# A change to a kernel

A Trainium2 kernel in raw Bass. Each change is traced through the code before it is run; then its result is given, and at the end why.

## The inputs

From the reference program:

~~~python
D_MODEL = 1024
BATCH = 1
SEQ = 512
DEPTH = 1
CTX_LEN = 256
GRID_W = 64
D_MIX = D_MODEL
D_ATTN = D_MIX // 2
D_CONV = D_MIX - D_ATTN
HEAD_DIM = 64
N_Q_HEADS = D_ATTN // HEAD_DIM
N_KV_HEADS = 2
GROUP = N_Q_HEADS // N_KV_HEADS
ROPE_AXIS_DIM = HEAD_DIM // 2
ROPE_THETA = 10000.0
Q_BLOCK = 128
CONV_WIDTH = 31
CONV_PAD = (CONV_WIDTH - 1) // 2
EPS = 1e-6
Q_LO, Q_HI = 0, D_ATTN
K_LO, K_HI = Q_HI, Q_HI + N_KV_HEADS * HEAD_DIM
V_LO, V_HI = K_HI, K_HI + N_KV_HEADS * HEAD_DIM
ZA_LO, ZA_HI = V_HI, V_HI + D_ATTN
GLU_LO, GLU_HI = ZA_HI, ZA_HI + 2 * D_CONV
ZC_LO, ZC_HI = GLU_HI, GLU_HI + D_CONV
D_IN = ZC_HI
N_MIXERS = 2
MIX_WIDTH = 3 * D_MODEL // 4
MEM_WIDTH = D_MODEL - MIX_WIDTH
MEM_HEADS = 4
MEM_HEAD_DIM = MEM_WIDTH // MEM_HEADS
MEM_TOKENS = 256
RWKV_HEADS = MIX_WIDTH // HEAD_DIM
DECAY_LORA = 64
ICLR_LORA = 64
GATE_LORA = 128
RWKV_COLS = 3 * MIX_WIDTH + DECAY_LORA + ICLR_LORA + GATE_LORA
RWKV_IN = RWKV_COLS + MEM_WIDTH
D_FF = 4 * D_MODEL
def setup_inputs(seed=0):
    out = dict(first_inputs(seed))
    for name, value in second_inputs(seed + 1).items():
        if name != "x":
            out[name + "_2"] = value
    return out
def setup_inputs(seed=0):
    import zlib
    import numpy as np
    out = dict(_drawn_inputs(seed))
    spreads = {}
    factors = {'ctx': 3.117,
     'b_mod': 2.964,
     'q_norm_w': 8.0,
     'k_norm_w': 8.0,
     'conv_b': 7.034,
     'conv_ln_w': 3.613,
     'conv_ln_b': 8.0,
     'b_pw': 5.864,
     'mem_norm_g_2': 8.0,
     'mem_q_norm_g_2': 8.0,
     'mem_k_norm_g_2': 8.0,
     'rw_w2_2': 4.837,
     'rw_a0_2': 3.578,
     'rw_k_k_2': 11.239,
     'rw_lnx_g_2': 11.696,
     'rw_lnx_b_2': 55.264,
     'norm_ffn_g_2': 3.637,
     'rw_r_k_2': 3.107}
    for name, (base, spread) in spreads.items():
        noise = np.random.default_rng([zlib.crc32(name.encode()), seed]).standard_normal(out[name].shape)
        drawn = base * np.exp(spread * noise) if base else spread * noise
        out[name] = jnp.asarray(drawn.astype(out[name].dtype))
    for name, factor in factors.items():
        out[name] = (out[name] * factor).astype(out[name].dtype)
    return out
~~~

## The kernel

This version passes the check below. Parts that the changes do not touch are left out, as marked.

~~~python
from contextlib import ExitStack
import numpy as np
import concourse.bass as bass
from concourse import mybir
F32 = mybir.dt.float32
F32R = mybir.dt.float32r
ALU = mybir.AluOpType
ACT = mybir.ActivationFunctionType
AX = mybir.AxisListType.X
P = 128
D = 1024
DK = D // P
S = 512
SC = 256
SM = 256
DH = 64
NQ = 4
CK = 4
TAPS = 31
PAD = (TAPS - 1) // 2
SKEYS = SC + S
KT = SKEYS // P
# ... lines 23 to 42 left out
SBUF_AT, SBUF_WORDS = 4128, 57344
QT = S // P
STEPS = NQ * QT
MUNITS = 2 * 2 * (S // P)
MU_CHAIN = 2 * len(LEVELS)
# ... lines 48 to 53 stand in the diff
IN_TAPS = [0] + [4, 5] * 3 + [4] + [8, 9, 6, 4, 4, 4, 3] + [4] * 5 + [5, 3]
LATE_TAPS = CK * TAPS - sum(IN_TAPS)
assert 0 < LATE_TAPS <= TAPS
AMID_TAPS = 2
BESIDE_ATTENTION = {n: ("gate_m", 2 * n, 2 * n + 2) for n in range(DK // 2)}
BESIDE_ATTENTION.update({5: ("gate_t", 0, DK), 7: ("cmean", 0, 2), 8: ("cmean", 2, CK), 10: ("cvar", 0, 2),
                         11: ("cvar", 2, CK)})
BESIDE_ATTENTION.update({15 + n: (f"pw{n}", 0, CK) for n in range(CK)})
VEC = [("norm_w", 8), ("b_shift", 8), ("b_scale", 8), ("b_gate", 8), ("qn", 1), ("kn", 1),
       ("conv_b", 4), ("ln_w", 4), ("ln_b", 4), ("b_pw", 4), ("conv_w", 4 * TAPS), ("mu", 20),
       ("w0", 6), ("a0", 6), ("k_k", 6), ("k_a", 6), ("r_k", 6), ("lnx_g", 6), ("lnx_b", 6),
       ("g_mix", 8), ("g_ffn", 8), ("g_mem", 8), ("mqn", 1), ("mkn", 1), ("cc", 16)]
AT = {}
_n = 0
for _k, _w in VEC:
    AT[_k] = _n
# ... lines 70 to 75 left out
TAB = [("cos", S), ("sin", S), ("reset", S), ("rot", P), ("heads", P), ("ones", P), ("ident", P),
# ... lines 77 to 83 left out
BLOCKS = (["kmem0", "kmem1"]
          + [f"shift{k}" for k in range(DK)] + [f"scale{k}" for k in range(DK)] + ["vmem0", "vmem1"]
          + [f"{x}{i}" for i in range(CK) for x in "ag"]
          + ["k", "v"] + [f"q{j}" for j in range(NQ)] + [f"zc{i}" for i in range(CK)]
          + [f"za{j}" for j in range(NQ)] + [f"gate{k}" for k in range(DK)] + ["pw0", "pw1"]
# ... lines 89 to 108 left out
assert len(BESIDE_CHAIN) == len(CHAIN) and MU_CHAIN + len(CHAIN) + 4 == MUNITS + MAHEAD + 1
# ... lines 110 to 115 left out
QZ_BLOCKS = [f"q{j}" for j in range(NQ)] + [f"zc{i}" for i in range(CK)] + [f"za{j}" for j in range(NQ)]
def psum_order():
# ... lines 118 to 122 left out
    for i in range(CK):
        add(f"a{i}", f"g{i}")
    add("kx", "kc", "hs2", "rot0", "hs3", "vx", "v_lo")
    for n, x in enumerate(QZ_BLOCKS):
# ... lines 127 to 129 left out
        elif n <= NQ:
            add(f"hs{3 + n}", f"rot{n}")
    for u in range(STEPS + VALUE_LAG):
        if u < STEPS:
            for h in range(2):
                o.append((f"s{u}_{h}", 2, 2 * h))
        t, v = u - TURN_LAG, u - VALUE_LAG
        for h in range(2):
            if 0 <= t < STEPS:
                for x in range(2):
                    o.append((f"pt{t}_{h}_{x}", 1, 4 + x))
            if h == 0 and v >= 0 and v % QT == 0:
                o.append((f"o{v // QT}", 1, 6))
        if u in BESIDE_ATTENTION and BESIDE_ATTENTION[u][1] == 0:
            o.append((BESIDE_ATTENTION[u][0], 1, 7))
    add(*(f"out{m}" for m in range(DK)), "h1_sum", "wdad", "gd")
    side = [0]
    def aside(*names):
        for n in names:
            o.append((n, 1, side_banks[0][side[0] % len(side_banks[0])]))
            side[0] += 1
    side_banks = [(4, 5)]
    def memory_unit(i):
# ... lines 153 to 157 left out
        if v >= 0 and v % 8 == 0:
            o.append((f"mo{v // 8}", 1, 7))
    add(*(f"{x}_0" for x in "kwArv"), "kks_0", "bon_0", *(f"{x}_1" for x in "wAkr"), "kks_1")
    for p in range(NP):
# ... lines 162 to 185 left out
        o.append((f"gr_{p}", 2, 2))
        o.append((f"f_{p}", 2, 0))
        o.append((f"yu_{p}", 2, 4 if final else 6))
        if final:
            side_banks[0] = (6, 3)
        for n in CHAIN:
            o.append((f"h_{p}_{n}", 1, n % 2))
            if n == CHAIN[0]:
                o.append((f"yh_{p}", 1, 2))
# ... lines 195 to 203 left out
    for n, x in enumerate(("gm", "gv", "gg")):
        memory_unit(MU_CHAIN + len(CHAIN) + n)
        o.append((f"{x}_{NP - 1}", 1, n % 2))
# ... lines 207 to 221 left out
def psum_plan():
    last, fulls, frees, at, plan = [None] * 8, [0] * 8, [0] * 8, 0, {}
    for name, n, pinned in psum_order():
# ... lines 225 to 227 left out
        before = []
        for b in range(here, here + n):
            if last[b] is not None and last[b] not in before:
                before.append(last[b])
            last[b] = name
        assert name not in plan, name
        plan[name] = (here, n, fulls[here], frees[here], before)
        at = here + n
    return plan
def last_product(block):
    for g in ("shift", "scale", "gate"):
# ... lines 239 to 242 left out
def build(nc, small, tables, xT, ctxT, memT, weights, saved, outT):
    plan = psum_plan()
    with ExitStack() as ctx:
        room = [SBUF_AT]
        placed = {}
        def sb(name, *shape):
            words = int(np.prod(shape[1:]))
            placed[name] = room[0]
            t = nc.alloc_sbuf_tensor_at(name, list(shape), F32, offset=4 * room[0])
            room[0] += -(-words // 8) * 8
            assert room[0] <= SBUF_WORDS
            return t
        def over(name, base, at, *shape):
            return nc.alloc_sbuf_tensor_at(name, list(shape), F32R, offset=4 * (placed[base] + at))
        def sem(name):
            return ctx.enter_context(nc.semaphore(name))
        ring = sb("ring", P, RING, D)
        X = sb("residual", P, DK, S)
        U = sb("normed", P, DK, S)
        CAT = sb("mixed", P, DK, S)
        TB = sb("tables_sb", P, NTAB)
        SV = sb("small_sb", P, NSMALL)
        KVM = sb("memory_keys_values", P, (2 + MT) * SM)
        KMEM = KVM[:, 0:2 * SM].rearrange("p (a b) -> p a b", a=2)
        VMEM = KVM[:, 2 * SM:].rearrange("p (a b) -> p a b", a=MT)
        SG = sb("sigmoids", P, 2, S)
        HS = sb("head_squares", P, 2, S)
        HR = sb("head_rstd", P, 2, S)
        RS = sb("rstd", P, 2, S)
        QW = sb("weighted", P, S)
        T12 = sb("t1_t2", P, 2, S)
        T1, T2 = T12[:, 0, :], T12[:, 1, :]
        MOD = sb("mod_cols", P, 3, DK, 2)
        SMALLT = sb("small_temps", P, 112)
        SILU = sb("silu_cols", P, DK * GROUP_COLS)
        WORKW = 22656
        work = sb("work", P, WORKW)
        psum = ctx.enter_context(nc.psum_tensor("psum", [P, 8 * S], F32))
        def region(at, *shape):
            n = int(np.prod(shape))
            v = work[:, at:at + n]
            assert at + n <= WORKW
# ... lines 285 to 290 left out
        CV = region(4 * S, CK, S)
        MEM = region(8 * S, DK, SM)
        CTX = region(12 * S, DK, SC)
        PT = region(8 * S, TURNED, SKEYS)
        at = 16 * S
        GLU = region(at, CK, S + 2 * PAD); at += CK * (S + 2 * PAD)
        QD = region(at, NQ, S)
        SQ1 = region(at, DK, S)
        NORMED = U[:].rearrange("p a b -> p (a b)")
        PR = [NORMED[:, n * SKEYS:(n + 1) * SKEYS] for n in range(PROBS - 1)]
        PR.append(region(at + NQ * S, SKEYS)); at += 2 * NQ * S
        KTT = region(at, SKEYS); at += SKEYS
        VT = region(at, KT, P); at += SKEYS
        ZC = region(at, CK, S); at += CK * S
        ZA = region(at, NQ, S); at += NQ * S
        CT = region(at, S); at += S
        MODROW = [T1, region(at, S)]
        at = 0
# ... lines 309 to 312 left out
        AR.append(region(at, 2, NC, C)); at += 2 * S
# ... lines 314 to 320 left out
        at = half + 6 * S
# ... lines 322 to 330 left out
        NT, Y, MAK, MRK = map(heads_first, (NT, Y, MAK, MRK))
        TK, TV = map(pairs_first, (TK, TV))
# ... lines 333 to 341 left out
        WH.append(over("out_weights_high", "work", 0, P, 2, D))
        WL.append(over("out_weights_low", "work", 16 * S, P, 2, D))
        WH.append(over("pair_weights_high", "ring", 2 * D, P, 2, D))
        WL.append(over("pair_weights_low", "ring", 4 * D, P, 2, D))
        WH.append(over("weights_high", "work", 2 * FH_TILES * S, P, 2, D))
        WL.append(over("weights_low", "work", 2 * FH_TILES * S + 2 * D, P, 2, D))
# ... lines 348 to 355 left out
        assert half + DK * S <= 2 * FH_TILES * S and 2 * FH_TILES * S + 4 * D <= WORKW
# ... lines 357 to 360 left out
        def tab(name):
            return TB[:, TAT[name][0]:TAT[name][0] + TAT[name][1]]
        def mask(name, *times):
            m = tab(name)
            for _ in times:
                m = m[:, None]
            return m.to_broadcast([P, *times, C])
        def rows(half):
            return slice(half * DH, (half + 1) * DH)
# ... lines 370 to 373 left out
        def by_parity(name):
            return bank(name).rearrange("p (q n) -> p q n", q=PARITIES)
        NEG = SMALLT[:, 0:12]
        KA1 = SMALLT[:, 12:18]
        MU1 = SMALLT[:, 18:38]
# ... lines 379 to 385 stand in the diff
        slot = [sem(f"slot_loaded{i}") for i in range(RING)]
        tables_in, small_in, mem_in, x_in, ctx_in = map(
            sem, ("tables_in", "small_in", "mem_in", "x_in", "ctx_in"))
        x_saved = sem("residual_saved")
        token_tables_in = sem("token_tables_in")
        mod_block_used = sem("mod_block_used")
        squares, rstd, normed = sem("squares_ready"), sem("rstd_ready"), sem("normed_ready")
        res_squares, tiles_summed = sem("residual_squares_ready"), sem("squares_summed_over_tiles")
        c_exp, c_den, c_sig, c_ready = map(sem, ("c_exp", "c_den", "c_sigmoid", "c_silu_ready"))
        mod_ready = sem("modulation_ready")
        consts_ready = sem("derived_columns_ready")
        sig_exp, sig_den, sig_out = map(sem, ("sigmoid_exp", "sigmoid_denominator", "sigmoid_ready"))
        head_sq, head_rs = sem("head_squares_ready"), sem("head_rstd_ready")
# ... lines 399 to 404 stand in the diff
        low_used = sem("tanh_placed")
        scan_done, exps_done = sem("log_decays_ready"), sem("decays_ready")
        kk_sq, kk_rs, bonus_in = sem("kk_squares"), sem("kk_rstd"), sem("bonus_in")
        ab_ready = sem("a_and_b_ready")
        gt_ready = sem("transitions_ready")
        kd_ready, r_ready, key_step, gn_done = map(sem, ("decayed_keys_ready", "r_ready", "key_step", "gn_done"))
        x_first = sem("inverse_started")
        gn_sq, gn_rs = sem("gn_squares"), sem("gn_rstd")
        w_high, w_low, half_used = map(sem, ("weights_high_ready", "weights_low_ready", "first_down_block_used"))
        cat_high, cat_low = sem("mixed_high_ready"), sem("mixed_low_ready")
        out_high, out_low = sem("gated_high_ready"), sem("gated_low_ready")
        u_high, u_low = sem("normed_high_ready"), sem("normed_low_ready")
        h_relu, h_high, h_low = map(sem, ("hidden_relu", "hidden_high_ready", "hidden_low_ready"))
        out_stored = sem("out_stored")
        act_step, vec_step = sem("act_step"), sem("vec_step")
        def bank(name, w=None, rows=slice(0, P)):
            b, n = plan[name][:2]
# ... lines 422 to 427 stand in the diff
            return free[plan[name][0]], plan[name][3]
        def group(q):
            return sum(q >= SPLIT_AT[n] for n in ("out0", "wdad", "mix0"))
        def split_used(q):
            name = SPLIT[q]
# ... lines 433 to 439 left out
        def full_inc(ins, name):
            ins.then_inc(full[plan[name][0]], 1)
        def free_inc(ins, name):
            ins.then_inc(free[plan[name][0]], 1)
        sigmoids = ([(f"g{i}", True, is_free(f"a{i}")) for i in range(CK)]
                    + [(f"zc{i}", False, is_free(f"zc{i}")) for i in range(CK)]
                    + [(f"za{j}", False, is_free(f"za{j}")) for j in range(NQ)]
                    + [(f"conv{i}", False, (conv_act, i + 1)) for i in range(CK)]
# ... lines 448 to 450 left out
        for n, (name, frees, _) in enumerate(sigmoids):
            kept += not frees
            sig_at[name] = (n, is_free(name) if frees else (sig_exp, kept))
        heads = ([("kmem0", is_free("kmem0")), ("kmem1", is_free("kmem1")), ("kx", (k_ready, 1)),
                  ("kc", is_free("kc"))] + [(f"q{j}", (q_ready, j + 1)) for j in range(NQ)]
# ... lines 456 to 506 left out
        def _(pe):
            order = iter(psum_order())
            def take(name, w=None, rows=slice(0, P)):
                assert next(order)[0] == name, name
                for before in plan[name][4]:
                    pe.wait_ge(*is_free(before))
                return bank(name, w, rows)
# ... lines 514 to 544 left out
            def in_product(block_name, name, each=None):
                full_inc(split_product(block_name, take(name), lambda k: UH[:, k, :], lambda k: UL[:, k, :],
                                       each=each), name)
            def one(name, stationary, moving, w=S):
                full_inc(pe.matmul(take(name, w), stationary, moving, start=True, stop=True), name)
            def head_sums(n, w=S):
                pe.wait_ge(head_sq, n + 1)
                one(f"hs{n}", tab("heads"), HS[:, n % 2, 0:w], w)
            def rotate(n, name):
                pe.wait_ge(*is_free(name))
                one(f"rot{n}", tab("rot"), QW[:])
            def modulation(g, lo, hi):
                if lo == 0:
                    outs[g] = take(f"{g}_m")
                for k in range(lo, hi):
                    wt = loaded(f"{g}{k}")
                    for half in range(2):
# ... lines 562 to 564 left out
                        if k >= DK - 2:
                            full_inc(ins, f"{g}_m")
                    if k < DK - 2:
                        ins.then_inc(mod_block_used, 1)
            def modulation_turn(g, rows):
                pe.wait_ge(*is_free(f"{g}_m"))
                out = take(f"{g}_t", 2 * DK)
                for k in range(DK // 2):
                    last = pe.matmul(out[:, 4 * k:4 * k + 4], rows[:, k * P:(k + 1) * P], tab("pick"), start=True, stop=True)
                full_inc(last, f"{g}_t")
# ... lines 575 to 579 left out
            sum_over("ctx_sum", lambda k: SQ[:, k, SM:SM + SC], DK, SC)
# ... lines 581 to 588 left out
            one("x_sum", tab("ones"), SQ[:, 0, :])
# ... lines 590 to 592 left out
            out = take("vmem")
# ... lines 594 to 599 left out
            full_inc(last, "vmem")
            def modulated_tile(n, k):
                pe.wait_ge(u_low, n + 1)
            for i in range(CK):
# ... lines 604 to 607 left out
            project("k", "kc", lambda k: CTX[:, k, :], SC)
            head_sums(2)
            rotate(0, "kx")
            head_sums(3, SC)
            in_product("v", "vx")
            wt = loaded("v")
            out = take("v_lo", SC)
            for t in range(SC // P):
# ... lines 616 to 618 left out
            full_inc(last, "v_lo")
            for n, x in enumerate(QZ_BLOCKS):
                in_product(x, x)
                if n == 0:
                    pe.wait_ge(*is_free("vx"))
                    out = take("v_hi")
                    for t in range(S // P):
                        last = pe.transpose(out[:, t * P:(t + 1) * P], RS[:, 0, t * P:(t + 1) * P], tab("ident"))
                    full_inc(last, "v_hi")
                elif n <= NQ:
                    head_sums(3 + n)
                    rotate(n, f"q{n - 1}")
            def turn(name, tiles, src):
                out = take(name, tiles * P)
                for t in range(tiles):
                    last = pe.transpose(out[:, t * P:(t + 1) * P], src[:, t * P:(t + 1) * P], tab("ident"))
                full_inc(last, name)
            def beside_attention(i):
                name, lo, hi = BESIDE_ATTENTION.get(i, (None, 0, 0))
                if name is None:
                    return
                if name == "gate_m":
                    modulation("gate", lo, hi)
                    return
                if name == "gate_t":
                    modulation_turn("gate", MODROW[0])
                    return
                if lo == 0:
                    outs["beside"] = take(name)
                if name[:2] == "pw":
                    n = int(name[2])
                    wt = loaded(f"pw{n // 2}")
                for k in range(lo, hi):
                    if name == "cmean":
                        pe.wait_ge(conv_out, CK if k == CK - 1 else CK - 1)
                        weight, src = tab("ones"), CV[:, k, :]
                    elif name == "cvar":
                        pe.wait_ge(conv_sq, 1)
                        weight, src = tab("ones"), SQ[:, k, :]
                    else:
                        pe.wait_ge(conv_act, k + 1)
                        at = (n % 2 * CK + k) * P
                        weight, src = wt[:, at:at + P], CV[:, k, :]
                    ins = pe.matmul(outs["beside"], weight, src, start=k == 0, stop=k == CK - 1)
                if hi == CK:
                    full_inc(ins, name)
# ... lines 665 to 667 left out
            def score_pair(u):
                j, qt = divmod(u, QT)
                pe.wait_ge(q_ready, j + 1)
                s = [take(f"s{u}_{h}") for h in range(2)]
                for lo, hi in ((0, S), (S, SKEYS)):
                    for h in range(2):
                        rows = slice(h * DH, (h + 1) * DH)
                        ins = pe.matmul(s[h][:, lo:hi], QD[rows, j, qt * P:(qt + 1) * P], KTT[rows, lo:hi],
                                        start=True, stop=True)
# ... lines 677 to 686 stand in the diff
                    pe.wait_ge(*is_free(f"pt{v}_1_{x}"))
                for t in range(KT):
                    for h in range(2):
                        last = pe.matmul(o[h * DH:(h + 1) * DH, qt * P:(qt + 1) * P],
                                         VT[:, t, h * DH:(h + 1) * DH],
                                         PT[:, (2 * v + h) % TURNED, t * P:(t + 1) * P],
                                         start=t == 0, stop=t == KT - 1)
                        if qt == QT - 1 and t == KT - 1:
                            full_inc(last, f"o{j}")
            for u in range(STEPS + VALUE_LAG):
                if u < STEPS:
                    score_pair(u)
                t, v = u - TURN_LAG, u - VALUE_LAG
                if 0 <= t < STEPS:
                    turn_probs(t, 0)
                if v >= 0:
                    if v % QT == 0:
                        o = take(f"o{v // QT}")
# ... lines 705 to 710 stand in the diff
            for m in range(DK):
                full_inc(split_product(f"out{m}", take(f"out{m}"), lambda k: OUTH[:, k, :], lambda k: OUTL[:, k, :],
                                       order=OUT_ORDER, each=gated_tile if m == 0 else None), f"out{m}")
            pe.wait_ge(tiles_summed, 2)
            one("h1_sum", tab("ones"), SQ1[:, 0, :])
            def pair_tile(n, k):
                pe.wait_ge(u_low, DK + n + 1)
            for x in ("wdad", "gd"):
                full_inc(split_product(x, take(x), lambda k: UHX[:, k, :], lambda k: UL[:, k, :],
                                       each=pair_tile if x == "wdad" else None), x)
            def memory_unit(i):
                if i < MUNITS:
                    j, h, qt = i // 8, i // 4 % 2, i % 4
                    pe.wait_ge(*is_free(f"qm{j}"))
# ... lines 725 to 731 stand in the diff
                    j, h, qt = v // 8, v // 4 % 2, v % 4
                    if v % 8 == 0:
                        outs["mo"] = take(f"mo{j}")
                    pe.wait_ge(*is_free(f"et{v}"))
                    for t in range(MT):
                        last = pe.matmul(outs["mo"][h * DH:(h + 1) * DH, qt * P:(qt + 1) * P],
                                         VMEM[:, t, (2 * j + h) * DH:(2 * j + h + 1) * DH],
                                         MPT[:, v % 2, t * P:(t + 1) * P], start=t == 0, stop=t == MT - 1)
                    if v % 8 == 7:
                        full_inc(last, f"mo{j}")
            def project_part(name, lo, hi):
                x = name[0]
                if lo == 0:
                    outs[x] = take(name)
                last = split_product(name, outs[x], lambda k: UHX[:, k, :], lambda k: UL[:, k, :], order=range(lo, hi),
                                     first=lo == 0, last=hi == DK)
                if hi == DK:
                    full_inc(last, name)
# ... lines 750 to 753 left out
            def kk_sum(p):
                pe.wait_ge(kk_sq, p + 1)
                one(f"kks_{p}", tab("heads"), HS[:, 0, :])
            def bonus_sum(p):
                pe.wait_ge(bonus_in, p + 1)
                one(f"bon_{p}", tab("heads"), T2)
            def gn_mean(p):
                pe.wait_ge(*is_free(f"yh_{p}"))
                one(f"gm_{p}", tab("heads"), CAT[:, p, :])
            def gn_square(p):
                pe.wait_ge(gn_sq, p + 1)
                one(f"gv_{p}", tab("heads"), HS[:, 1, :])
# ... lines 766 to 768 left out
            def turn_pairs(name, src):
                out = take(name).rearrange("p (c n) -> p c n", c=G)
                for c in range(G):
                    last = pe.transpose(out[:, c, :], src[:, 2 * c:2 * c + 2, :], tab("ident"))
                full_inc(last, name)
            QH = [(q, h) for q in range(PARITIES) for h in range(HEADS)]
            def flipped_products(p):
                a, b = AR[p % 2][:, 0], B[p % 2]
                take(f"nf_{p}")
                out = flipped(f"nf_{p}")
                for k, (x, y) in enumerate(((b, a), (a, b))):
                    for c in range(G):
                        for q, h in QH:
                            ins = pe.matmul(out[rows(1 - q), h, k, c, :], x[rows(h), 2 * c + q, :],
                                            y[rows(h), 2 * c + q, :], start=True, stop=True)
                            if (k, c) == (1, G - 1):
                                full_inc(ins, f"nf_{p}")
            def key_products(name, p, x):
                take(name)
                out = by_head(name)
                for c in range(G):
                    for q, h in QH:
                        ins = pe.matmul(out[rows(q), h, c], x[rows(h), 2 * c + q, :],
                                        AR[p % 2][rows(h), :, 2 * c + q, :], start=True, stop=True)
                        if c == G - 1:
                            full_inc(ins, name)
            def times_inverse(name, h):
                out = take(name, G * C).rearrange("p (c t) -> p c t", c=G)
                for c in range(G):
                    for q in range(PARITIES):
                        ins = pe.matmul(out[rows(q), c, :], NT[rows(1 - q), h, c, :], XN[rows(1 - q), h, c, :],
                                        start=True, stop=True)
                        if c == G - 1:
                            full_inc(ins, name)
            def inverse_update(name, h):
                take(name)
                out = bank(name).rearrange("p (k c t) -> p k c t", k=2, t=C)
                for c in range(G):
                    for q in range(PARITIES):
                        for k in range(2):
# ... lines 809 to 814 left out
                            if c == G - 1:
                                full_inc(ins, name)
# ... lines 817 to 1006 left out
        def _(act):
            steps = [0]
            def link(ins):
                steps[0] += 1
                ins.then_inc(act_step, 1)
                act.wait_ge(act_step, steps[0])
# ... lines 1013 to 1054 left out
            act.activation(SQ[:, :, SM:SM + SC], CTX, ACT.Square).then_inc(squares, 1)
# ... lines 1056 to 1094 left out
            for n, x in enumerate(IN_BLOCKS):
# ... lines 1096 to 1100 left out
                if x == "k":
                    head_norm("kx", weight=col("kn"))
                    head_norm("kc", SC)
                if x == "v":
                    copy_out("vx", RS[:, 0, :])
                    flat = VT.rearrange("p a b -> p (a b)")
                    copy_out("v_lo", flat[:, 0:SC], SC)
                if x == "q0":
                    copy_out("v_hi", flat[:, SC:SKEYS], S)
# ... lines 1110 to 1113 left out
                if n > SPLIT_AT["q0"] and n <= SPLIT_AT["q0"] + NQ:
# ... lines 1115 to 1118 left out
            def exp_scores(i, out, name, w):
                free_inc(act.activation(out, bank(name, w), ACT.Exp,
                                        bias=NEGMAX[:, i % 4:i % 4 + 1],
                                        accum_out=ROWSUM[:, i % 4:i % 4 + 1]), name)
            def exp_pair(u, h):
                i = 2 * u + h
                act.wait_ge(negmax, i + 1)
                if i >= PROBS:
                    before = i - PROBS
                    act.wait_ge(*is_full(f"pt{before // 2}_{before % 2}_1"))
                exp_scores(i, PR[i % PROBS], f"s{u}_{h}", SKEYS)
# ... lines 1130 to 1133 left out
            act.wait_ge(q_ready, NQ)
            for u in range(STEPS + TURN_LAG):
                t = u - TURN_LAG
                if t >= 0:
                    turned_out(t, 0)
                if u < STEPS:
# ... lines 1140 to 1143 left out
                if u == 4:
                    modulation_rows("gate", MODROW[0])
                if u == 9:
                    act.wait_ge(*is_free("cmean"))
                    act.activation(SQ[:, 0:CK, :], CV, ACT.Square).then_inc(conv_sq, 1)
                if u == 11:
                    rms("cvar", RS[:, 1, :], S, 1.0 / (CK * P), EPS, conv_rs)
                if u in (12, 13):
                    for n in (2 * u - 24, 2 * u - 23):
                        act.wait_ge(conv_ln, n + 1)
                        sigmoid_start(f"conv{n}", CV[:, n, :])
                    for n in (2 * u - 24, 2 * u - 23):
                        sigmoid_end(f"conv{n}")
            weights_high(SPLIT_AT["out0"])
            weights_high(SPLIT_AT["out0"] + 1)
            for k in OUT_ORDER:
                act.wait_ge(*is_free(f"o{k}" if k < NQ else f"pw{k - NQ}"))
                act.activation(OUTH[:, k, :], CAT[:, k, :], ACT.Copy).then_inc(out_high, 1)
            for m in range(DK):
                if m + 2 < DK:
                    weights_high(SPLIT_AT["out0"] + m + 2)
                act.wait_ge(*is_free(f"out{m}"))
                act.activation(SQ1[:, m, :], X[:, m, :], ACT.Square).then_inc(res_squares, 1)
            weights_high(SPLIT_AT["wdad"])
# ... lines 1168 to 1182 left out
            sigmoid("wd", T1[0:DH, :], scale=-2.0, rows=slice(0, DH))
            act.wait_ge(*is_free("gd"))
            sigmoid("gd_sig", T2, out=SGD)
            def memory_unit(i):
                if i < MUNITS:
                    act.wait_ge(negmax, 2 * STEPS + i + 1)
# ... lines 1189 to 1193 left out
            def values_out(p):
                copy_out(f"yu_{p}", CAT[:, p, :].rearrange("p (c q t) -> p q c t", c=G, q=PARITIES),
                         src=by_parity(f"yu_{p}")[:, :, 0:G * C].rearrange("p q (c t) -> p q c t", c=G))
            def pair_inputs(p):
# ... lines 1198 to 1208 left out
                link(act.activation(EL, LG, ACT.Exp, scale=-DECAY))
# ... lines 1210 to 1215 left out
            def key_norm(p):
                act.wait_ge(*is_free(f"kks_{p}"))
                link(act.activation(HR[:, 0, :], HR[:, 0, :], ACT.Ln, scale=KK_SCALE))
# ... lines 1219 to 1225 left out
            def gn_squares(p):
                act.wait_ge(*is_free(f"gm_{p}"))
                act.activation(HS[:, 1, :], CAT[:, p, :], ACT.Square).then_inc(gn_sq, 1)
            def gn_rstd(p):
                rms(f"gv_{p}", HR[:, 1, :], S, 1.0 / DH, GN_EPS, gn_rs)
# ... lines 1231 to 1264 left out
            def mixed_high(k):
                act.activation(CATH[:, k, :], CAT[:, k, :], ACT.Copy).then_inc(cat_high, 1)
# ... lines 1267 to 1302 left out
        def _(vec):
            steps = [0]
            def link(ins):
                steps[0] += 1
                ins.then_inc(vec_step, 1)
                vec.wait_ge(vec_step, steps[0])
# ... lines 1309 to 1321 left out
            def add_squares(tiles, m, ready):
# ... lines 1323 to 1325 left out
                ins = vec.tensor_tensor(tiles[:, 0, :], tiles[:, 0, :], tiles[:, m, :], ALU.add)
# ... lines 1327 to 1356 left out
            for k in range(DK):
                ins = vec.tensor_tensor(U[:, k, :], X[:, k, :], RS[:, 0, :], ALU.mult)
# ... lines 1359 to 1393 left out
            def glu(i):
                s = sigmoid_of(f"g{i}")
                vec.wait_ge(*is_full(f"a{i}"))
                free_inc(vec.tensor_tensor(GLU[:, i, PAD:PAD + S], bank(f"a{i}"), s, ALU.mult), f"a{i}")
# ... lines 1398 to 1418 left out
            def rotary(n, rs):
                link(vec.tensor_tensor(T1, QW[:], tab("cos"), ALU.mult))
                vec.wait_ge(*is_full(f"rot{n}"))
                free_inc(vec.tensor_tensor(T2, bank(f"rot{n}"), tab("sin"), ALU.mult), f"rot{n}")
                vec.wait_ge(*is_free(f"rot{n}"))
                link(vec.tensor_tensor(T1, T1, T2, ALU.add))
# ... lines 1425 to 1438 left out
            for n, x in enumerate(IN_BLOCKS):
# ... lines 1440 to 1449 left out
                if x == "k":
# ... lines 1451 to 1453 left out
                    vec.tensor_tensor(KTT[:, SC:SKEYS], T1, HR[:, 0, :], ALU.mult).then_inc(k_ready, 1)
                    vec.wait_ge(head_rs, 4)
                    free_inc(scaled_product(KTT[:, 0:SC], bank("kc", SC), col("kn"), HR[:, 1, 0:SC]), "kc")
                if n > SPLIT_AT["q0"] and n <= SPLIT_AT["q0"] + NQ:
                    queries(int(IN_BLOCKS[n - 1][1]))
                if x[0] == "z":
                    s = sigmoid_of(x)
                    out = ZC if x[1] == "c" else ZA
                    free_inc(vec.tensor_tensor(out[:, int(x[2]), :], bank(x), s, ALU.mult), x)
                taps = convolve_on(taps, more)
            def row_max(i, name, w):
                vec.wait_ge(*is_full(name))
                one = slice(i % 4, i % 4 + 1)
                vec.tensor_reduce(NEGMAX[:, one], bank(name, w), AX, ALU.max, negate=True).then_inc(negmax, 1)
            def divide(i, name, probs):
                vec.wait_ge(*is_free(name))
# ... lines 1470 to 1486 stand in the diff
                if u >= QT + VALUE_LAG and (u - VALUE_LAG) % QT == 0:
                    gated_heads((u - VALUE_LAG) // QT - 1)
                if 16 <= u < 16 + CK:
                    n = u - 16
                    vec.wait_ge(*is_full(f"pw{n}"))
                    free_inc(scaled_product(CAT[:, NQ + n, :], bank(f"pw{n}"), col("b_pw", n), ZC[:, n, :], ALU.add),
                             f"pw{n}")
                if u == 9:
                    vec.wait_ge(*is_full("cmean"))
                    for n in range(CK):
                        ins = scaled_sum(CV[:, n, :], bank("cmean"), -1.0 / (CK * P), CV[:, n, :])
                    free_inc(ins, "cmean")
                if u < STEPS:
# ... lines 1500 to 1506 stand in the diff
                    modulation_columns("gate", 2, "b_gate")
                if u in (12, 13):
                    vec.wait_ge(conv_rs, 1)
                    for n in (2 * u - 24, 2 * u - 23):
                        link(scaled_product(CV[:, n, :], CV[:, n, :], col("ln_w", n), RS[:, 1, :]))
                        vec.tensor_scalar(CV[:, n, :], CV[:, n, :], col("ln_b", n), None, ALU.add).then_inc(conv_ln, 1)
                if u in (13, 14):
                    for n in (2 * u - 26, 2 * u - 25):
                        s = sigmoid_of(f"conv{n}")
                        vec.tensor_tensor(CV[:, n, :], CV[:, n, :], s, ALU.mult).then_inc(conv_act, 1)
                if u in (12, 13):
                    for n in (2 * u - 24, 2 * u - 23):
                        denominator(f"conv{n}")
            gated_heads(NQ - 1)
            vec.wait_ge(*is_full(f"pw{CK - 1}"))
            free_inc(scaled_product(CAT[:, NQ + CK - 1, :], bank(f"pw{CK - 1}"), col("b_pw", CK - 1), ZC[:, CK - 1, :],
                                    ALU.add), f"pw{CK - 1}")
            weights_low(SPLIT_AT["out0"])
            for n, k in enumerate(OUT_ORDER):
                vec.wait_ge(out_high, n + 1)
                vec.tensor_tensor(OUTL[:, k, :], CAT[:, k, :], OUTH[:, k, :].bitcast(F32), ALU.subtract
# ... lines 1528 to 1530 left out
            for m in range(DK):
# ... lines 1532 to 1534 left out
                free_inc(scaled_sum(X[:, m, :], bank(f"out{m}"), MOD[:, 2, m, 0:1], X[:, m, :]), f"out{m}")
# ... lines 1536 to 1551 left out
            free_inc(shift_end("wdad", 1, MU_WDAD, T1), "wdad")
            weights_low(SPLIT_AT["wdad"] + 2)
            vec.wait_ge(*is_free("wdad"))
            vec.tensor_copy(TZ[DH:P, :], T1[DH:P, :])
            free_inc(shift_end("gd", 2, MU_GD, T2), "gd")
            weights_low(SPLIT_AT["gd"] + 2)
            denominator("wd", slice(0, DH))
            s = sigmoid_of("wd", slice(0, DH))
            vec.tensor_scalar(TZ[0:DH, :], s, 2.0, -1.0, ALU.mult, ALU.add).then_inc(low_used, 1)
            denominator("gd_sig")
            def memory_queries(i):
                vec.wait_ge(head_rs, 9 + i)
                free_inc(scaled_product(QM[:, i, :], bank(f"qm{i}"), MQN8, HR[:, i, :]), f"qm{i}")
            def memory_heads(j):
                vec.wait_ge(*is_full(f"mo{j}"))
                free_inc(vec.tensor_copy(CAT[:, NP + j, :], bank(f"mo{j}")), f"mo{j}")
# ... lines 1568 to 1574 left out
            def pair_input(p, x):
                i = "krv".index(x)
                free_inc(shift_end(f"{x}_{p}", 3 + 3 * p + i, MU_PAIR + 3 * p + i, (K0, R0, V0)[i]), f"{x}_{p}")
# ... lines 1578 to 1582 left out
            def running_sums(p):
# ... lines 1584 to 1586 left out
                link(vec.tensor_tensor_scan(LG, tab("reset"), EL, 0.0, ALU.mult, ALU.add))
                vec.tensor_tensor(T1, LG, EL, ALU.subtract).then_inc(scan_done, 1)
            def changed_key(p):
                vec.wait_ge(sig_out, sig_at[f"A_{p}"][0] + 1)
                link(vec.tensor_scalar(QW[:], AV, col("k_a", p), KA1[:, p:p + 1], ALU.mult, ALU.add))
                vec.wait_ge(*is_free(f"k_{p}"))
                link(vec.tensor_tensor(QW[:], QW[:], K0, ALU.mult))
                vec.wait_ge(*is_free(f"r_{p}"))
                scaled_product(T2, R0, col("r_k", p), QW[:]).then_inc(bonus_in, 1)
            def least_norm(p):
                vec.wait_ge(*is_full(f"kks_{p}"))
                free_inc(vec.tensor_scalar(HR[:, 0, :], bank(f"kks_{p}"), KK_LEAST, None, ALU.max), f"kks_{p}")
            def bonus(p):
# ... lines 1600 to 1603 left out
                free_inc(vec.tensor_tensor(BV[p % 2], bank(f"bon_{p}"), V0, ALU.mult), f"bon_{p}")
# ... lines 1605 to 1634 left out
            def gate(p):
# ... lines 1636 to 1665 left out
                vec.tensor_tensor(NT, flipped(f"nf_{p}")[:, :, 0], mask("before", HEADS, G), ALU.mult)
# ... lines 1667 to 1685 left out
                        vec.tensor_tensor(MAK, by_head(f"ka_{p}")[:, :, :, 0], mask("before", HEADS, G), ALU.mult)
# ... lines 1687 to 1907 left out
        at = (A_AT if name[0] == "a" else G_AT) + int(name[1]) * P
# ... lines 1909 to 1919 left out
    vec = {
        "norm_w": columns(a["norm_w"][0]), "b_shift": columns(b_mod[0:D]), "b_scale": columns(b_mod[D:2 * D]),
        "b_gate": columns(b_mod[2 * D:]), "qn": columns(two([a["q_norm_w"][0]] * 2)),
        "kn": columns(two([a["k_norm_w"][0]] * 2)), "conv_b": columns(a["conv_b"][0]),
        "ln_w": columns(a["conv_ln_w"][0]), "ln_b": columns(a["conv_ln_b"][0]), "b_pw": columns(a["b_pw"][0]),
        "conv_w": conv_w.T.reshape(CK, P, TAPS).transpose(1, 0, 2).reshape(P, -1),
# ... lines 1926 to 1946 left out
~~~

## The check

Each version is built for the chip and then run in the instruction-level simulator with its race detector on. The run must end, and the outputs must be finite and agree with the reference within bounds. A version can fail by a data race, a semaphore race, a deadlock, NaN or inf, wrong values, a read of memory that it has not written, or a refusal by the build. The simulator fills memory that was never written with NaN and refuses most reads of bytes that still belong to an earlier tile. The race detector takes semaphore waits and drains, with what follows from them, as order. Queue order serves between TensorE's matmuls and transposes, except in the row-tile case below; on another engine it does not order a compute instruction's write after an earlier compute instruction's read, whatever the distance. It also counts as data races, when nothing orders them, two engines on one PSUM bank and 32-partition quadrant, reads included; two matmuls from different row tiles of one tiling mode into one bank and quadrant; and two Pool instructions in which different Q7 cores both read or both write the same 16 partitions, the cores being counted from each operand's start partition. A wait on an engine's compute instruction covers its earlier compute instructions. Most reads of SBUF or PSUM bytes last written under another tensor's name are refused, padding included.

## Change 1, to the kernel above

~~~diff
--- before.py
+++ after.py
@@ -48,6 +48,7 @@
 ROTATE_7 = -1
 TURN_LAG, VALUE_LAG = 2, 3
 PROBS, TURNED = 2 * VALUE_LAG, 4
+INVERSES = 8
 TURN_HALF = KT // 2
 CONV_STEP = 4
 MAHEAD = 3
@@ -379,7 +380,8 @@
         SILU_C = SILU[:].rearrange("p (k w) -> p k w", k=DK)
         QN8, MQN8 = SMALLT[:, 38:39], SMALLT[:, 39:40]
         SILU_E = SMALLT[:, 54:70]
-        NEGMAX, ROWSUM, ROWINV = (SMALLT[:, 72 + 4 * i:76 + 4 * i] for i in range(3))
+        NEGMAX, ROWSUM = (SMALLT[:, 72 + 4 * i:76 + 4 * i] for i in range(2))
+        ROWINV = SMALLT[:, 80:80 + 2 * INVERSES]
         ELC = [SMALLT[:, 96 + i * NC:96 + (i + 1) * NC] for i in range(2)]
         full = [sem(f"psum_full{b}") for b in range(8)]
         free = [sem(f"psum_free{b}") for b in range(8)]
@@ -399,6 +401,8 @@
         q_ready, k_ready = sem("q_ready"), sem("k_ready")
         zeroed = sem("zeroed")
         negmax, probs_scaled = sem("negmax_ready"), sem("probs_scaled")
+        inverse_ready, inverse_spread, gate_scaled = map(
+            sem, ("inverse_sums_ready", "inverse_sums_spread", "gate_scaled"))
         conv_out, conv_sq, conv_rs, conv_ln, conv_act = map(
             sem, ("conv_out", "conv_squares", "conv_rstd", "conv_normed", "conv_act"))
         partial = sem("shift_partial")
@@ -422,6 +426,7 @@
             return psum[rows, b * S:b * S + (w or n * S)]
         def bank_on(name):
             return psum[:, plan[name][0] * S:8 * S]
+        SPREAD = psum[:, 0:4 * S].rearrange("p (a b) -> p a b", a=2)[:, :, SKEYS:SKEYS + SC]
         def is_full(name):
             return full[plan[name][0]], plan[name][2]
         def is_free(name):
@@ -677,10 +682,20 @@
                         if hi == SKEYS:
                             full_inc(ins, f"s{u}_{h}")
             def turn_probs(t, h):
-                pe.wait_ge(probs_scaled, 2 * t + h + 1)
+                pe.wait_ge(*is_free(f"s{t}_{h}"))
                 for x in range(2):
                     turn(f"pt{t}_{h}_{x}", TURN_HALF,
                          PR[(2 * t + h) % PROBS][:, x * TURN_HALF * P:(x + 1) * TURN_HALF * P])
+            def spread_inverse(t):
+                j, qt = divmod(t, QT)
+                pe.wait_ge(inverse_ready, t + 1)
+                if qt == 0 and j:
+                    pe.wait_ge(gate_scaled, j)
+                for h in range(2):
+                    i = (2 * t + h) % (2 * INVERSES)
+                    ins = pe.matmul(SPREAD[h * DH:(h + 1) * DH, qt // 2, qt % 2 * P:(qt % 2 + 1) * P],
+                                    ROWINV[:, i:i + 1].to_broadcast([P, DH]), tab("ident"), start=True, stop=True)
+                ins.then_inc(inverse_spread, 1)
             def value_pair(v, o):
                 j, qt = divmod(v, QT)
                 for x in range(2):
@@ -705,6 +720,7 @@
                     value_pair(v, o)
                 if 0 <= t < STEPS:
                     turn_probs(t, 1)
+                    spread_inverse(t)
                 beside_attention(u)
             def gated_tile(n, k):
                 pe.wait_ge(out_low, n + 1)
@@ -725,7 +741,7 @@
                     one(f"e{i}", QM[rows(h), j, qt * P:(qt + 1) * P], KMEM[rows(h), j, :], SM)
                 v = i - MAHEAD
                 if 0 <= v < MUNITS:
-                    pe.wait_ge(probs_scaled, 2 * STEPS + v + 1)
+                    pe.wait_ge(probs_scaled, v + 1)
                     turn(f"et{v}", MT, MPR[:, v % (MAHEAD + 1), :])
                 v = i - MAHEAD - 1
                 if v >= 0:
@@ -1470,17 +1486,20 @@
                 one = slice(i % 4, i % 4 + 1)
                 link(vec.reciprocal(ROWINV[:, one], ROWSUM[:, one]))
                 vec.tensor_scalar(probs, probs, ROWINV[:, one], None, ALU.mult).then_inc(probs_scaled, 1)
-            def divide_pair(u):
+            def invert_pair(u):
                 for h in range(2):
                     vec.wait_ge(*is_free(f"s{u}_{h}"))
-                i = 2 * u % 4
-                link(vec.reciprocal(ROWINV[:, i:i + 2], ROWSUM[:, i:i + 2]))
-                for h in range(2):
-                    probs = PR[(2 * u + h) % PROBS]
-                    vec.tensor_scalar(probs, probs, ROWINV[:, i + h:i + h + 1], None,
-                                      ALU.mult).then_inc(probs_scaled, 1)
+                if u >= INVERSES:
+                    vec.wait_ge(inverse_spread, u - INVERSES + 1)
+                i, at = 2 * u % 4, 2 * u % (2 * INVERSES)
+                vec.reciprocal(ROWINV[:, at:at + 2], ROWSUM[:, i:i + 2]).then_inc(inverse_ready, 1)
+            def scaled_gate(j):
+                vec.wait_ge(inverse_spread, QT * (j + 1))
+                gate = ZA[:, j, :].rearrange("p (a b) -> p a b", a=2)
+                vec.tensor_tensor(gate, SPREAD, gate, ALU.mult).then_inc(gate_scaled, 1)
             def gated_heads(j):
                 vec.wait_ge(*is_full(f"o{j}"))
+                vec.wait_ge(gate_scaled, j + 1)
                 free_inc(vec.tensor_tensor(CAT[:, j, :], bank(f"o{j}"), ZA[:, j, :], ALU.mult), f"o{j}")
             vec.wait_ge(*is_free("za3"))
             for u in range(STEPS + VALUE_LAG):
@@ -1500,7 +1519,9 @@
                     for h in range(2):
                         row_max(2 * u + h, f"s{u}_{h}", SKEYS)
                 if 1 <= u <= STEPS:
-                    divide_pair(u - 1)
+                    invert_pair(u - 1)
+                if u >= QT + TURN_LAG and (u - TURN_LAG) % QT == 0:
+                    scaled_gate((u - TURN_LAG) // QT - 1)
                 if CONV_STEP * u < LATE_TAPS:
                     taps = convolve_on(taps, min(CONV_STEP, LATE_TAPS - CONV_STEP * u))
                 if u == 6:
~~~

### Trace

1. The hunks in order:
   - A constant `INVERSES = 8`.
   - `ROWINV` grows from `SMALLT` columns 80..83 to 80..95. `NEGMAX` and `ROWSUM` stay at 72..79.
   - New semaphores `inverse_ready`, `inverse_spread`, `gate_scaled`.
   - A PSUM view `SPREAD` over banks 0..3, made outside the plan.
   - `turn_probs` waits on `is_free(s{t}_{h})`. A new TensorE routine `spread_inverse(t)` is called after `turn_probs(t, 1)`.
   - The memory unit's wait on `probs_scaled` loses its `2 * STEPS` offset.
   - On VectorE, `divide_pair` becomes `invert_pair`, `scaled_gate(j)` is added, and `gated_heads` gains a wait.

2. `ROWINV` space. 80 + 2·8 = 96, and `ELC` starts at 96, so the two views do not overlap. The memory-side division still uses `ROWINV[:, i % 4]`, columns 80..83. Whether a left-out line uses columns 84..95 cannot be seen here.

3. Where does `SPREAD` lie? `psum[:, 0:2048]` is split into two parts of 1024 words, and each part gives columns 768..1023.
   - Part 0 is words 768..1023, which is bank 1, columns 256..511.
   - Part 1 is words 1792..2047, which is bank 3, columns 256..511.
   - `psum_order` pins `s{u}_{h}` as two banks at 2h. `s{u}_0` is words 0..767 (banks 0 and 1) and `s{u}_1` is words 1024..1791 (banks 2 and 3).

   The bytes are disjoint, but banks 1 and 3 are shared with the scores.

4. Do the values come out right? The stationary operand is the inverse column broadcast over 64 columns and the moving operand is the identity, so out[m, n] = ROWINV[n]. Head h lands on partitions 64h..64h+63 and query n lands along the columns. For qt = 0..3 the target is part qt // 2, columns (qt % 2)·128. That matches `ZA[:, j, :]` viewed as two parts of 256. Dividing after the value product equals dividing before it. The score matmuls' `start=True` clears written-bits in banks 1 and 3 but not data, and each spread matmul is a complete single group, so nothing accumulates wrongly. The arithmetic closes.

5. Removed waits: does `turn_probs` still see finished probabilities? `exp_scores` frees `s{t}_{h}` with the same ACTIVATE that writes `PR`, so the new wait covers that write. `exp_pair` reuses a `PR` slot after `is_full(pt{before}..._1)`, the last TensorE read of it. VectorE no longer touches `PR`. This closes.

6. `ROWSUM` reuse. `exp_pair(2)` rewrites slots 0 and 1, which `invert_pair(0)` reads at VectorE trip 1. `exp_pair(2)` waits for `negmax` 5, incremented by `row_max` in VectorE trip 2, after that reciprocal on the same engine. A wait covers earlier instructions, so this closes.

7. `ROWINV` ring. `invert_pair(8)` rewrites columns 80 and 81 after `inverse_spread >= 1`, which covers `spread_inverse(0)`. `spread_inverse(t)` waits for `inverse_ready >= t + 1`, incremented by the reciprocal itself. Both directions are ordered.

8. Can the waits form a cycle?
   - TensorE trip 6 runs `spread_inverse(4)` and waits for `gate_scaled >= 1`.
   - VectorE trip 6 runs `row_max` on s6, `invert_pair(5)`, then `scaled_gate(0)`, which needs `inverse_spread >= 4`, given in TensorE trip 5. `score_pair(6)` precedes the waiting spread.
   - The last trip, u = 18, gives `scaled_gate(3)`, needing 16 spreads. t = 15 is issued in TensorE trip 17.
   - `gated_heads(0)` at trip 7 needs `gate_scaled >= 1`, already issued at trip 6.

   No cycle appears.

9. Semaphore counts. `probs_scaled` now counts only the memory part's divisions, v + 1 for unit v, since no attention instruction increments it. `negmax` still counts 2·STEPS for attention, consistent with ScalarE's `2 * STEPS + i + 1`. Each new semaphore has one incrementing engine.

10. Is the spread write ordered against readers of the score banks? Take TensorE trip u = 2: `score_pair(2)` fills banks 0..3, then `turn_probs(0, 0)`, `turn_probs(0, 1)` and `spread_inverse(0)`, which writes bank 1 on all four quadrants.
    - VectorE trip 2 runs `row_max(4, "s2_0", SKEYS)`, which reads words 0..767, bank 1 included. It waits only for s2_0 full.
    - TensorE's waits before the spread include free s1 (in `take`), free s0_0 and s0_1, free of the pt0_0 tiles, and `inverse_ready >= 1`.
    - That last increment comes from `invert_pair(0)` in VectorE trip 1, before `row_max(4)`. It says nothing about trip 2.

11. Could the pt tiles supply the missing order? `take("pt0_1_x")` needs pt0_0_x freed. ScalarE's `turned_out(0, 0)` stands first in its trip 2, ahead of the exponentials of s2 under `if u < STEPS`. Even the left-out lines 1140 to 1143 come after it, so freeing pt0_0 does not imply `exp_pair(2, 0)` or `row_max(4)` is done. No printed TensorE wait before the spread names s2's release; `score_pair(3)` does that only in the next trip.

12. The result is TensorE writing bank 1 while VectorE `row_max` and then ScalarE `Exp` read bank 1 in the same quadrants, unordered. The Trainium skill's PSUM page states that two engines on one bank and quadrant collide even at disjoint columns. With qt = 2, 3 the same happens in bank 3 against `s{u}_1`.

13. The reading side is no better. In VectorE trip 6, `scaled_gate(0)` reads banks 1 and 3 after `row_max(12)` and `row_max(13)`. Those maxima release ScalarE's `Exp` on s6_0 and s6_1, reading the same banks. `scaled_gate(0)` waits only for `inverse_spread >= 4`. ScalarE waits for `negmax`, incremented before the gate. `score_pair(7)` waits for the exponentials but not for `gate_scaled`, so its writes can also meet this read.

14. Ranking: values, counts and progress hold, while the bank conflict arises from trip 2 onward and repeats nearly every trip. `SPREAD` bypasses the plan's full and free semaphores, so no printed wait separates it from the score readers. The forecast is a data race, first between the spread matmul and the readers of s2.

Verdict before the run: it fails with a data race (chance of passing: 4 in 100).

### Result

The version failed with a data race.

~~~text
PsumBankConflict: PSUM bank conflict (core 0): PE WRITE(psum) and the earlier Activation READ(psum) both use PSUM bank 1, partitions 0-31, and nothing orders them: the earlier instruction is Activation instruction #127 and engine PE is only synchronized with Activation instructions through #126.
Prior Instruction I-8722 : ACT Activation wait:S[negmax_ready]>=5 out=[dt.float32@normed_51_set+3072:[[4096, 128], [1, 768]], dt.float32@small_temps_63_set+76:[[112, 128], [1, 1]]] in=[dt.float32@psum_set:[[4096, 128], [1, 768]], dt.float32@small_temps_63_set+72:[[112, 128], [1, 1]], 1, 0] func=ActivationFunctionType.Exp  update:S[psum_free0]++1
Current Instruction I-1313 :  PE Matmult wait:S[inverse_sums_ready]>=1 out=[dt.float32@psum_set+768:[[4096, 64], [1, 128]]] in=[dt.float32@tables_sb_53_set+1920:[[2692, 128], [1, 128]], dt.float32@small_temps_63_set+80:[[112, 128], [0, 64]]] start_tensor_calc=True stop_tensor_calc=True tile_size=(128, 64) tile_position=(0, 0) 
~~~

## Trying a fix

Steps 10 to 12: I-8722 (`negmax_ready` >= 5) is the `Exp` on `s2_0`; I-1313 is `spread_inverse(0)`'s first matmul, bank 1, word 768. TensorE knows Activation only through #126, not #127. The spread, and `scaled_gate` likewise, must wait until the newest scores in banks 0 to 3 are free.

~~~diff
--- before.py
+++ after.py
@@ -690,4 +690,6 @@
                 j, qt = divmod(t, QT)
                 pe.wait_ge(inverse_ready, t + 1)
+                for h in range(2):
+                    pe.wait_ge(*is_free(f"s{min(t + TURN_LAG, STEPS - 1)}_{h}"))
                 if qt == 0 and j:
                     pe.wait_ge(gate_scaled, j)
@@ -1496,4 +1498,6 @@
             def scaled_gate(j):
                 vec.wait_ge(inverse_spread, QT * (j + 1))
+                for h in range(2):
+                    vec.wait_ge(*is_free(f"s{min(QT * (j + 1) + TURN_LAG, STEPS - 1)}_{h}"))
                 gate = ZA[:, j, :].rearrange("p (a b) -> p a b", a=2)
                 vec.tensor_tensor(gate, SPREAD, gate, ALU.mult).then_inc(gate_scaled, 1)
~~~

Each spread then follows both readers of the current scores, and the next readers follow a later score matmul. `scaled_gate` at trips 6, 10, 14 and 18 waits for s6, s10, s14 and s15; the existing `gate_scaled` wait in `spread_inverse` precedes the next scores. Those exponentials' own waits name only earlier turns and maxima, and no cycle shows in the printed lines. Risks are left-out uses of `SMALLT` columns 84 to 95 and a left-out wait that closes a cycle. Chance of passing: 82 in 100.

The patched version passed the check.

The run confirms the added order: the version passed, though it was not run on a chip. The patch cures the fault. It gives up overlap: `beside_attention(u)`, and at trips 6, 10 and 14 VectorE's work after `scaled_gate`, now stand behind the current exponentials. At trip 18 the wait on s15 adds nothing, since `invert_pair(15)` made it at trip 16. A spread for qt 0 or 1 touches bank 1 alone, yet also waits for `s{u}_1`. The `scaled_gate` hunk was never tested alone. The run ended, so the added waits close no cycle. The printed code alone does not show that in full, because Activation lines are left out.

## Why change 1 failed

The deciding rule comes from the check: two engines on one PSUM bank and 32-partition quadrant need an order between them, reads included. Before the change, TensorE reached banks 0 to 3 in this loop only through `take` in `score_pair`, which waits for the last scores' release, and the division stayed in SBUF. `SPREAD` had no such wait. On a chip this harms the result if the two accesses coincide (not run).

The trace in hindsight. The forecast of the trace was right. Steps 10 to 12 decided it, with the bank sum of step 3.

Step 13 is false in part: "`score_pair(7)` waits for the exponentials but not for `gate_scaled`". `spread_inverse(4)`, in TensorE trip 6, already waits `gate_scaled` >= 1, ahead of `score_pair(7)` on that queue, so those writes follow the gate's read.

Its other claim, `scaled_gate(0)` against the Exp reads of s6, stands in the code, but no run showed it. The patched version orders the two with a wait for the release of both s6 tiles, and keeps `SPREAD` in banks 1 and 3. Step 11 holds whatever the lines left out after `if u < STEPS` contain, since they come after `turned_out(t, 0)`. It does rest on the body of `turned_out`, which is left out, and the message bears it out.

To carry over. When a change places a new PSUM result in the unused columns of banks that a plan gives to other tiles, check the order of its writes and of its reads, by bank and quadrant, against every access that another engine makes there, because a wait on the new operand's producer does not by itself cover them.
